# Recurrence-branch gate moved to token-major and into the recurrence generator, with earlier output-sum loads, a constant-fed PE warm-up, gain rows streamed on SP and a split final normalisation

A Trainium2 kernel in Tile, reviewed for correctness before it was run.

## The reference

~~~python
import jax, jax.numpy as jnp
from jax import lax
import numpy as np
D_MODEL = 2048
BATCH = 1
SEQ = 256
DEPTH = 2
CHUNK = 64
LEFT_CHUNKS = 8
BAND = (LEFT_CHUNKS + 1) * CHUNK
MAX_REL = 128
N_MEM = 256
MIX_WIDTH = D_MODEL
A_WIDTH = MIX_WIDTH // 2
A_HEADS = 8
A_HEAD_DIM = A_WIDTH // A_HEADS
B_WIDTH = MIX_WIDTH // 4
B_HEADS = 4
B_DV = B_WIDTH // B_HEADS
B_DK = B_DV // 2
B_KEY_WIDTH = B_HEADS * B_DK
GATE_RANK = 16
GATE_TAU = 16.0
M_WIDTH = MIX_WIDTH // 4
M_HEADS = 4
M_HEAD_DIM = M_WIDTH // M_HEADS
IN_SPLITS = (A_WIDTH, A_WIDTH, A_WIDTH, A_WIDTH,
             B_KEY_WIDTH, B_KEY_WIDTH, B_WIDTH, B_WIDTH, GATE_RANK,
             M_WIDTH, M_WIDTH)
IN_WIDTH = sum(IN_SPLITS)
VALUE_SPLITS = (2, 6)
DEEPNORM_ALPHA = (2.0 * DEPTH) ** 0.25
DEEPNORM_BETA = (8.0 * DEPTH) ** -0.25
LN_EPS = 1e-5
RMS_EPS = 1e-6
NEG_INF = -1e30
kernel_name = "hybrid_chunk_attn_gla_mem_deepnorm"
def layer_norm(x, g, b):
    xf = x.astype(jnp.float32)
    mu = jnp.mean(xf, axis=-1, keepdims=True)
    var = jnp.mean(jnp.square(xf - mu), axis=-1, keepdims=True)
    y = (xf - mu) * lax.rsqrt(var + LN_EPS) * g.astype(jnp.float32) + b.astype(jnp.float32)
    return y.astype(x.dtype)
def chunk_band_attention(q, k, v, rel_table):
    B, S, H, Dh = q.shape
    nc = S // CHUNK
    qc = q.reshape(B, nc, CHUNK, H, Dh)
    pad = ((0, 0), (LEFT_CHUNKS * CHUNK, 0), (0, 0), (0, 0))
    kp = jnp.pad(k, pad).reshape(B, nc + LEFT_CHUNKS, CHUNK, H, Dh)
    vp = jnp.pad(v, pad).reshape(B, nc + LEFT_CHUNKS, CHUNK, H, Dh)
    k_band = jnp.concatenate([kp[:, i:i + nc] for i in range(LEFT_CHUNKS + 1)], axis=2)
    v_band = jnp.concatenate([vp[:, i:i + nc] for i in range(LEFT_CHUNKS + 1)], axis=2)
    scores = jnp.einsum('bnqhd,bnkhd->bnhqk', qc, k_band).astype(jnp.float32) * (Dh ** -0.5)
    dist = jnp.arange(CHUNK)[:, None] + LEFT_CHUNKS * CHUNK - jnp.arange(BAND)[None, :]
    rel_idx = jnp.clip(dist, -MAX_REL, MAX_REL) + MAX_REL
    bias = rel_table[:, rel_idx].astype(jnp.float32)
    key_chunk = jnp.arange(nc)[:, None] - LEFT_CHUNKS + (jnp.arange(BAND) // CHUNK)[None, :]
    valid = key_chunk >= 0
    scores = jnp.where(valid[None, :, None, None, :], scores + bias[None, None], NEG_INF)
    p = jax.nn.softmax(scores, axis=-1).astype(v.dtype)
    out = jnp.einsum('bnhqk,bnkhd->bnqhd', p, v_band)
    return out.reshape(B, S, H, Dh)
def gla_chunk_recurrence(q, k, v, log_g):
    B, S, H, DK = q.shape
    DV = v.shape[-1]
    nc = S // CHUNK
    f32 = jnp.float32
    def to_chunks(t):
        return jnp.moveaxis(t.astype(f32).reshape(B, nc, CHUNK, H, t.shape[-1]), 1, 0)
    qs = to_chunks(q * (DK ** -0.5))
    ks, vs, gs = to_chunks(k), to_chunks(v), to_chunks(log_g)
    def step(state, inp):
        qc, kc, vc, gc = inp
        b = jnp.cumsum(gc, axis=1)
        decay = jnp.exp(-jnp.abs(b[:, :, None] - b[:, None, :]))
        attn = jnp.einsum('bihd,bjhd,bijhd->bhij', qc, kc, decay)
        o_intra = jnp.einsum('bhij,bjhv->bihv', attn, vc)
        o_inter = jnp.einsum('bihd,bhdv->bihv', qc * jnp.exp(b), state)
        b_last = b[:, -1]
        k_dec = kc * jnp.exp(b_last[:, None] - b)
        new_state = jnp.exp(b_last)[..., None] * state + jnp.einsum('bjhd,bjhv->bhdv', k_dec, vc)
        return new_state, o_intra + o_inter
    state0 = jnp.zeros((B, H, DK, DV), f32)
    _, out = lax.scan(step, state0, (qs, ks, vs, gs))
    return jnp.moveaxis(out, 0, 1).reshape(B, S, H, DV)
def memory_attention(q, mk, mv):
    s = jnp.einsum('bshd,bmhd->bhsm', q, mk).astype(jnp.float32) * (q.shape[-1] ** -0.5)
    p = jax.nn.softmax(s, axis=-1).astype(mv.dtype)
    return jnp.einsum('bhsm,bmhd->bshd', p, mv)
def hybrid_layer(x, mem, w_in, rel_table, gate_w, gate_b, gla_norm_g, w_mem_kv, w_out, ln_g, ln_b):
    B, S, _ = x.shape
    h = x @ w_in
    cuts = [int(c) for c in np.cumsum(IN_SPLITS)[:-1]]
    a_q, a_k, a_v, a_z, b_q, b_k, b_v, b_z, b_lr, m_q, m_z = jnp.split(h, cuts, axis=-1)
    heads_a = lambda t: t.reshape(B, S, A_HEADS, A_HEAD_DIM)
    y_a = chunk_band_attention(heads_a(a_q), heads_a(a_k), heads_a(a_v), rel_table).reshape(B, S, A_WIDTH)
    gate_logit = (b_lr @ gate_w + gate_b).astype(jnp.float32)
    log_g = jax.nn.log_sigmoid(gate_logit) / GATE_TAU
    heads_k = lambda t: t.reshape(B, S, B_HEADS, B_DK)
    o_b = gla_chunk_recurrence(heads_k(b_q), heads_k(b_k), b_v.reshape(B, S, B_HEADS, B_DV), heads_k(log_g))
    o_b = o_b * lax.rsqrt(jnp.mean(jnp.square(o_b), axis=-1, keepdims=True) + RMS_EPS) * gla_norm_g.astype(jnp.float32)
    y_b = o_b.reshape(B, S, B_WIDTH).astype(x.dtype)
    mkv = mem @ w_mem_kv
    mk, mv = jnp.split(mkv, 2, axis=-1)
    heads_m = lambda t: t.reshape(t.shape[0], t.shape[1], M_HEADS, M_HEAD_DIM)
    y_m = memory_attention(heads_m(m_q), heads_m(mk), heads_m(mv)).reshape(B, S, M_WIDTH)
    y = jnp.concatenate([y_a * jax.nn.silu(a_z), y_b * jax.nn.silu(b_z), y_m * jax.nn.silu(m_z)], axis=-1)
    out = y @ w_out
    return layer_norm(DEEPNORM_ALPHA * x + out, ln_g, ln_b)
def setup_inputs(seed: int = 0) -> dict:
    key = jax.random.key(seed)
    ks = jax.random.split(key, 12)
    f32 = jnp.float32
    x = jax.random.normal(ks[0], (BATCH, SEQ, D_MODEL), f32)
    mem = jax.random.normal(ks[1], (N_MEM, D_MODEL), f32)[None].repeat(BATCH, axis=0) \
        + 0.1 * jax.random.normal(ks[2], (BATCH, N_MEM, D_MODEL), f32)
    col_scale = jnp.concatenate([
        jnp.full((n,), DEEPNORM_BETA if i in VALUE_SPLITS else 1.0, f32) for i, n in enumerate(IN_SPLITS)])
    w_in = jax.random.normal(ks[3], (DEPTH, D_MODEL, IN_WIDTH), f32) * (D_MODEL ** -0.5) * col_scale
    a_rel_bias = 0.1 * jax.random.normal(ks[4], (DEPTH, A_HEADS, 2 * MAX_REL + 1), f32)
    b_gate_w = jax.random.normal(ks[5], (DEPTH, GATE_RANK, B_KEY_WIDTH), f32) * (GATE_RANK ** -0.5)
    b_gate_b = 0.1 * jax.random.normal(ks[6], (DEPTH, B_KEY_WIDTH), f32)
    b_norm_g = 1.0 + 0.02 * jax.random.normal(ks[7], (DEPTH, B_DV), f32)
    kv_scale = jnp.concatenate([jnp.ones((M_WIDTH,), f32), jnp.full((M_WIDTH,), DEEPNORM_BETA, f32)])
    w_mem_kv = jax.random.normal(ks[8], (DEPTH, D_MODEL, 2 * M_WIDTH), f32) * (D_MODEL ** -0.5) * kv_scale
    w_out = jax.random.normal(ks[9], (DEPTH, MIX_WIDTH, D_MODEL), f32) * (MIX_WIDTH ** -0.5) * DEEPNORM_BETA
    ln_g = 1.0 + 0.02 * jax.random.normal(ks[10], (DEPTH, D_MODEL), f32)
    ln_b = 0.02 * jax.random.normal(ks[11], (DEPTH, D_MODEL), f32)
    return {"x": x, "mem": mem, "w_in": w_in, "a_rel_bias": a_rel_bias, "b_gate_w": b_gate_w,
            "b_gate_b": b_gate_b, "b_norm_g": b_norm_g, "w_mem_kv": w_mem_kv, "w_out": w_out,
            "ln_g": ln_g, "ln_b": ln_b}
def reference(x, mem, w_in, a_rel_bias, b_gate_w, b_gate_b, b_norm_g, w_mem_kv, w_out, ln_g, ln_b):
    h = x
    for l in range(DEPTH):
        h = hybrid_layer(h, mem, w_in[l], a_rel_bias[l], b_gate_w[l], b_gate_b[l], b_norm_g[l],
                         w_mem_kv[l], w_out[l], ln_g[l], ln_b[l])
    return h
_drawn_inputs = setup_inputs
def setup_inputs(seed=0):
    import zlib
    import numpy as np
    out = dict(_drawn_inputs(seed))
    spreads = {}
    factors = {'mem': 7.456,
     'a_rel_bias': 8.0,
     'b_gate_w': 3.844,
     'b_gate_b': 8.0,
     'b_norm_g': 8.0,
     'w_mem_kv': 6.515}
    for name, (base, spread) in spreads.items():
        noise = np.random.default_rng([zlib.crc32(name.encode()), seed]).standard_normal(out[name].shape)
        drawn = base * np.exp(spread * noise) if base else spread * noise
        out[name] = __import__('jax').numpy.asarray(drawn.astype(out[name].dtype))
    for name, factor in factors.items():
        out[name] = (out[name] * factor).astype(out[name].dtype)
    return out
~~~

## The kernel before

This version passed the check below.

Parts that the change does not touch are left out, as marked.

~~~python
import math
from contextlib import ExitStack
import concourse.bass as bass
import concourse.tile as tile
from concourse import mybir
from concourse._compat import with_exitstack
F32 = mybir.dt.float32
F32R = mybir.dt.float32r
I32 = mybir.dt.int32
U8 = mybir.dt.uint8
AF = mybir.ActivationFunctionType
ALU = mybir.AluOpType
AX = mybir.AxisListType
P = 128
D = 2048
T = 256
L = 2
CH = 64
NEG = -1e30
ALPHA = (2.0 * L) ** 0.25
LN_EPS = 1e-5
RMS_EPS = 1e-6
SCALE = P ** -0.5
LEVELS = (32, 16, 8, 4, 2, 1)
VISITS = ((-1, 0), (1, 2), (3, 4), (5,))
PART_B = "WB" * 12
PART_A = "TW" * 16
QUARTERS = (3, 2)
OUT_B = ("BBBOBOBBKBKBOB", "BBKBKBKBKB")
OUT_A = ("TKTK" + "TO" * 10 + "OOO", "TK" * 4 + "TO" * 4 + "OOOO")
G_MK, G_MV, G_BQK, G_AQ0, G_AK0, G_AQ1, G_AK1, G_MQ, G_BZ, G_AZ0, G_AZ1, G_MZ, G_WO = range(13)
HI_AHEAD, LO_AHEAD, RAWS = 3, 2, 4
SUM_AHEAD = 10
ZEROS = 16
FILL = 5
AHEAD = 4000
class Load:
    def __init__(self, src, shape, home=None, quarter=None):
        self.src, self.shape, self.home, self.quarter = src, shape, home, quarter
        self.raw = self.hi = self.lo = self.room = None
        self.parts = None
        self.plus = None
        self.behind = None
@with_exitstack
def hybrid_trunk_kernel(
    ctx: ExitStack,
    tc: tile.TileContext,
    xT, memT, xn, w512, w256, w388, relw, gate_w, gate_b, norm_g, ln_g, ln_b,
    ident_d, lmask_d,
    out,
):
    nc = tc.nc
    pe, dve, act, pool, sp = nc.tensor, nc.vector, nc.scalar, nc.gpsimd, nc.sync
    ctx.enter_context(tc.manual_schedule(engines={mybir.EngineType.PE, mybir.EngineType.SP}))
    def enter(name, bufs=1, **kw):
        return ctx.enter_context(tc.tile_pool(name=name, bufs=bufs, **kw))
# ... lines 57 to 64 left out
    ps = psp.tile([P, 8, 512], F32, name="ps")
    uid = [0]
    def nm(s):
        uid[0] += 1
        return f"{s}_{uid[0]}"
    def mm(o, l, r, start, stop):
        pe.matmul(o, l, r, start=start, stop=stop, skip_group_check=True)
    def scratch(shape, dtype=F32):
        return sc.tile(shape, dtype, name=nm("sc"), tag="sc")
    def small(shape, tag, bufs=1):
        return sm.tile(shape, F32, name=nm(tag), tag=tag, bufs=bufs)
    def gated():
        return hd.tile([P, 2, T], F32, name=nm("sz"), tag="sz", bufs=2)
    waiting, active, aside, done, now = [], [], [], set(), [0]
    def step(among, e):
        among.remove(e)
# ... lines 81 to 83 left out
        else:
            among.append((e[0], now[0] + after))
    def tick():
        now[0] += 1
        for among in (aside, active):
            while among is active and waiting and len(active) < 2:
                active.append((waiting.pop(0), 0))
            for e in [e for e in among if e[1] <= now[0]]:
                step(among, e)
    def beside(gens):
        aside.extend((g, now[0] + 1) for g in gens)
    def finish(gens):
        while not all(g in done for g in gens):
            tick()
    free = [4, 5, 6, 7]
    def banks(n):
        while len(free) < n:
            yield 1
        return [free.pop(0) for _ in range(n)]
    def release(*bs):
        free.extend(bs)
    loads = []
    memq = [[] for _ in range(L)]
    xq = [[] for _ in range(L)]
    diff = [[] for _ in range(L)]
    def plan():
        for l in range(L):
            def keys(p):
                g = w512[l, G_MK].rearrange("(h q) p n -> q p h n", h=2)
                return Load(g[p // 2, :, :, p % 2 * 512:p % 2 * 512 + 512], (2, 512))
            def add_sums(b11, b12, b21, b22, n, pattern, beside):
                sums = []
                for q in range(len(b11)):
                    for k, d in enumerate(Load(None, (2, n)) for _ in range(4)):
                        d.sum = (q, k)
                        d.parts = [[(0, b11[q]), (1, b12[q])], [(2, b22[q])], [], [(3, b21[q])]][k]
                        sums.append(d)
                left = iter(sums)
                for c in pattern:
                    if c != "T":
                        loads.append(next(beside[c]))
                        continue
                    d = next(left)
                    d.at = len(loads)
                    if d.sum[0] and d.sum[1] < 2:
                        i = d.sum[0] * 4 - 4
                        d.behind = (sums[i + 2].at, sums[i + 1].at) if d.sum[1] == 0 else (sums[i + 3].at, sums[i + 2].at)
                    if d.sum[1] < 2:
                        early.append(d)
                    loads.append(d)
            def group(g, kp, n):
                loads.extend(Load(g[i], (kp, n)) for i in range(16 // kp))
            for p in range(8):
                if p % 2 == 0:
                    loads.append(Load(memT[p // 2], (4, T), "res" if l == 0 else None, (memq[l], p // 2)))
                loads.append(Load(w512[l, G_MV, p], (2, 512)))
                if p:
                    loads.append(keys(p - 1))
            loads.append(keys(7))
            for p in range(8):
                if l == 0 and p < 4:
                    loads.append(Load(xT[p], (4, T), "res", (xq[l], p)))
                if p == 4:
                    break
                loads.append(Load(w512[l, G_BQK, p], (4, 256)))
            stream = iter([Load(w512[l, g, p], (4, 256)) for g in (G_BQK, G_AQ0, G_AK0, G_AQ1) for p in range(8)][4:])
            b11, b12, b21, b22 = ([w388[l, n, 2 * q + k] for q in range(4)] for k, n in ((0, 0), (0, 1), (1, 0), (1, 1)))
            plain = iter([Load(b, (2, 388)) for b in b11 + b22 + b21])
            loads.extend(next(stream if c == "W" else plain) for c in PART_B)
            add_sums(b11, b12, b21, b22, 388, PART_A, dict(W=stream))
            group(w388[l, 2], 2, 388)
            loads.extend(stream)
            group(w388[l, 3], 2, 388)
            for g in (G_AK1, G_MQ, G_BZ, G_AZ0, G_AZ1, G_MZ):
                loads.extend(Load(w512[l, g, p], (4, 256)) for p in range(8))
            u, kq = [w512[l, G_WO + n] for n in range(2)], QUARTERS[l]
            b11, b12, b21, b22 = ([u[n][2 * q + k] for q in range(kq)] for k, n in ((0, 0), (0, 1), (1, 0), (1, 1)))
            last3 = [w256[l].rearrange("h q p n -> q p h n")[p // 2, :, :, p % 2 * 512:p % 2 * 512 + 512] for p in range(8)]
            plain = iter([Load(b, (2, 512)) for b in b11 + b22 + b21])
            kept = iter([Load(u[n][p], (2, 512)) for n in (1, 0) for p in range(2 * kq, 8)])
            others = iter([Load(w512[l, G_WO + 2, p], (2, 512)) for p in range(8)] +
                          ([] if l == L - 1 else [Load(b, (2, 512)) for b in last3]))
            beside = dict(B=plain, K=kept, O=others)
            loads.extend(next(beside[c]) for c in OUT_B[l])
            add_sums(b11, b12, b21, b22, 512, OUT_A[l], beside)
            if l == L - 1:
                for p, b in enumerate(last3):
                    home = ("asv", "mk", "mv", "qk", "qk")[p - 3] if p >= 3 else None
                    loads.append(Load(b, (2, 512), home))
                    if home:
                        loads[-1].room = p
    def operand():
        return opp.tile([P, 4, 2, T], F32R, name=nm("x"), tag="x")
    terms, rooms, early = [], [], []
    def room(p):
        if p == 3:
            rooms.append(opp.tile([P, 2, 2, 512], F32, name=nm("room"), tag="x"))
        return rooms[0][:, p - 3] if p < 5 else per.tile([P, 2, 512], F32, name=nm("raw"), tag=f"yr{p - 4}")
    def start_load(d):
        kp, n = d.shape
        if d.parts is not None:
            q, k = d.sum
            if q == k == 0:
                terms[:] = [pool_.tile([P, 2, n], F32, name=nm("term"), tag=tag) for pool_, tag in
                            ([(hd, "st"), (hd, "qb"), (hd, "term")] if n == 388 else [(per, "mk0"), (per, "mk1"), (per, "mv0")])] + [None]
            for i, src in d.parts:
                if i == 3:
                    terms[3] = wp.tile([P, kp, n], F32, name=nm("raw"), tag="raw")
# ... lines 192 to 196 left out
        else:
            d.raw = room(d.room) if d.room else wp.tile([P, kp, n], F32, name=nm("raw"), tag="raw")
        sp.dma_start(d.raw, d.src if len(d.src.shape) == 3 else d.src.rearrange("p (k n) -> p k n", k=kp))
    def weight_tiles(d):
        kp, n = d.shape
        if d.home in ("mk", "mv"):
            return [per.tile([P, kp, n], F32R, name=nm("w"), tag=f"{d.home}{i}") for i in range(2)]
        if d.home == "qk":
            return [hd.tile([P, kp, n], F32R, name=nm("w"), tag="qk", bufs=4) for i in range(2)]
        return per.tile([P, 2, kp, n], F32R, name=nm("w"), tag="asv").rearrange("p h k n -> h p k n")
    def high(d):
        if d.quarter:
            x = operand()
            d.quarter[0].append(x)
            d.hi, d.lo = x[:, :, 0], x[:, :, 1]
        elif d.home:
            d.hi, d.lo = weight_tiles(d)
        else:
            kp, n = d.shape
            d.hi = wp.tile([P, kp, n], F32R, name=nm("wh"), tag="wh", bufs=4)
        with tc.high_priority(AHEAD):
            if d.plus is not None:
                in_order(dve.tensor_tensor(d.raw, d.raw, d.plus, op=ALU.add))
            act.copy(d.hi, d.raw)
    def low(d):
        if d.lo is None:
            kp, n = d.shape
            d.lo = wp.tile([P, kp, n], F32R, name=nm("wl"), tag="wl", bufs=3)
        with tc.high_priority(AHEAD):
            in_order(dve.tensor_tensor(d.lo, d.raw, d.hi.bitcast(F32), op=ALU.subtract))
    def behind(instruction):
        tc.keep_in_program_order(instruction)
    def in_order(instruction):
        tc.stamp_issue_order_token(instruction.ins, "weights")
    at = dict(dma=0, hi=0, lo=0, use=0, sum=0)
    def raws(i):
        return sum(1 for d in loads[at["lo"]:i] if ringed(d))
    def ringed(d):
        return d.home != "res" and not d.room and (d.parts is None or d.sum[1] == 3)
    def advance(hi, lo):
        def dma(upto):
            while at["sum"] < len(early):
                d = early[at["sum"]]
                if d.at > at["lo"] + SUM_AHEAD or d.behind and (at["hi"] <= d.behind[0] or at["lo"] <= d.behind[1]):
                    break
                start_load(d)
                at["sum"] += 1
            while at["dma"] < min(upto, len(loads)):
                d = loads[at["dma"]]
                if ringed(d) and raws(at["dma"]) >= RAWS:
                    return
                if d not in early:
                    start_load(d)
                elif d.raw is None:
                    return
                at["dma"] += 1
        while at["hi"] < min(hi, len(loads)):
            dma(at["hi"] + 1)
            assert at["dma"] > at["hi"]
            high(loads[at["hi"]])
            at["hi"] += 1
            if at["lo"] < min(lo, at["hi"]):
                low(loads[at["lo"]])
                at["lo"] += 1
            dma(at["lo"] + RAWS + 3)
        while at["lo"] < min(lo, at["hi"]):
# ... lines 263 to 265 left out
    def take():
# ... lines 267 to 270 left out
        advance(u + 1 + HI_AHEAD, u + 1 + LO_AHEAD)
        return loads[u].hi, loads[u].lo
    def zeros(engine, n=512):
        z = wp.tile([P, 2, 512], F32R, name=nm("wh"), tag="wh", bufs=4)[:, 0, :n]
# ... lines 275 to 277 left out
    def later(instruction):
        sync = mybir.DependencyInfo(mybir.DependencyClass.Sync, mybir.DependencyReason.DATA)
        tc.add_manual_dep(instruction.ins, begun[0].name, sync, reason="behind the first weights")
    def begin():
        x, ws = loads[0], loads[1:3]
        xt = operand()
        x.quarter[0].append(xt)
        x.hi, x.lo = xt[:, :, 0], xt[:, :, 1]
        x.raw = res.rearrange("p t (s j n) -> p (t s) j n", s=2, j=4)[:, 0]
        for w in ws:
            w.raw = wp.tile([P, 2, 512], F32, name=nm("raw"), tag="raw")
            w.hi = wp.tile([P, 2, 512], F32R, name=nm("wh"), tag="wh", bufs=4)
            w.lo = wp.tile([P, 2, 512], F32R, name=nm("wl"), tag="wl", bufs=3)
        zero = zeros(dve, 256)
        whole = slice(None)
        first, second = slice(0, 256), slice(256, 512)
        for d, s in ((x, (whole, 0)), (ws[0], (whole,)), (x, (whole, slice(1, 4))), (ws[1], (whole,))):
            src = d.src if d is x else d.src.rearrange("p (k n) -> p k n", k=2)
            sp.dma_start(d.raw[s], src[s])
        parts = [(x, (whole, 0)), (ws[0], (whole, 0, first)), (ws[0], (whole, 0, second)), (ws[0], (whole, 1)), (x, (whole, 1)),
                 (x, (whole, 2)), (ws[1], (whole, 0)), (x, (whole, 3)), (ws[1], (whole, 1))]
        at["dma"] = 3
        for i in range(ZEROS):
            mm(ps[:, 2 + i % 2, :256], zero[:, :P], zero, True, True)
        for d, s in parts:
            cast = act.copy(d.hi[s], d.raw[s])
            dve.tensor_tensor(d.lo[s], d.raw[s], d.hi[s].bitcast(F32), op=ALU.subtract)
        begun.append(cast.ins)
        at["hi"] = at["lo"] = 3
    def stationary(a, w, x, j, start, stop):
        wh, wl = w
        hi, both = x[:, j, 0], x[:, j].rearrange("p h t -> p (h t)")
        for i in range(2):
            mm(ps[:, a + i], wh[:, i * P:(i + 1) * P], both, start, False)
        for i in range(2):
            mm(ps[:, a + i, T:], wl[:, i * P:(i + 1) * P], hi, False, stop)
    def moving(o, t, w, x, j, start, stop):
        wh, wl = w
        ts = slice(t * P, (t + 1) * P)
        mm(o, x[:, j, 0, ts], wh, start, False)
        mm(o, x[:, j, 1, ts], wh, False, False)
        mm(o, x[:, j, 0, ts], wl, False, stop)
    side = [0]
    def pair():
        side[0] = 2 - side[0]
        return side[0]
    def ws_pieces(l, put, after=None, first=None):
        for half in range(2):
            a = pair() if half or first is None else first
            for p in range(4):
# ... lines 328 to 336 left out
                yield
    def run(pieces, n=None):
        for _ in range(n) if n else iter(int, 1):
            if next(pieces, pieces) is pieces:
                return
    def differences(z0, z1, s24, s1, s3):
        a11, a21, a12, a22 = z0[:, :, :P], z0[:, :, P:], z1[:, :, :P], z1[:, :, P:]
        raw = hd.tile([P, 4, 2, P], F32, name=nm("raw"), tag="qb")
# ... lines 345 to 352 left out
    def x_differences(l, q, z0, z1):
        s24 = per.tile([P, 2, 2, 2, P], F32R, name=nm("s24"), tag=f"yr{q}")
# ... lines 355 to 362 left out
    def block(x, t, k):
        v = x[:, k * 2:k * 2 + 2, :, t * P:(t + 1) * P]
        return v[:, :, 0], v[:, :, 1]
    def plain_products(l, asv, n1, n2):
        for q in range(4):
            quarter(ps[:, 7, :388], block(xq[l][q], 0, 0), q == 0, False)
# ... lines 369 to 378 left out
        for q in range(4):
# ... lines 380 to 383 left out
            yield
    def sum_products(l, asv, n1, n2):
        q5, q7, q6, q4 = (ps[:, b, :388] for b in (4, 5, 6, 7))
        for q in range(4):
            s1, s2, s3, s4 = diff[l][q]
            for o, a in ((q5, s1), (q7, s3), (q6, s2), (q4, block(xq[l][q], 1, 1))):
# ... lines 390 to 399 left out
                yield
    def columned(v, kk, split, h=slice(0, 2)):
        return v[:, h, kk * 256:(kk + 1) * 256] if split else v[:, kk]
    def banked(o, split):
        return o.rearrange("p (h n) -> p h n", h=2) if split else o
    def as_pieces(x, n, put, split=False):
        a = pair()
        for p in range(8):
# ... lines 408 to 415 left out
            yield
    def total(dst, a, b, scale=1.0):
        act.mul(dst, b, scale)
        dve.scalar_tensor_tensor(dst, a, scale, dst, op0=ALU.mult, op1=ALU.add)
    def parts(hi, lo, src):
        act.copy(hi, src)
        dve.tensor_tensor(lo, src, hi.bitcast(F32), op=ALU.subtract)
# ... lines 423 to 436 left out
    def gla_inputs(l):
        gb = small([P, 2], "gb")
        ng = small([P, 1], "ng")
        raw = hd.tile([P, 256], F32, name=nm("gws"), tag="pairs0")
        for q in range(3):
            later(pool.dma_start(raw[32 * q:32 * q + 16], gate_w[l]))
            behind(act.copy(gw[32 * q:32 * q + 16], raw[32 * q:32 * q + 16]))
        behind(dve.tensor_tensor(gw[64:80], raw[64:80], gw[64:80].bitcast(F32), op=ALU.subtract))
        later(pool.dma_start(gb, gate_b[l]))
        later(pool.dma_start(ng, norm_g[l]))
        return gb, ng
    def gla(gb, ng, gq, gk, asv, yraw):
        gqf = gq.rearrange("p b t -> p (b t)")
        gkf = gk.rearrange("p b t -> p (b t)")
        pairs = [hd.tile([P, 4, CH], F32, name=nm("pairs"), tag=f"pairs{par}") for par in range(2)]
        chunks = lambda a: a.rearrange("p (g c) -> p g c", c=CH)
        pt, = yield from banks(1)
        for t in range(2):
            pe.transpose(ps[:16, pt, t * P:(t + 1) * P], asv[:, t, 0:16], ident)
        for q in (0, 2):
            act.copy(lrT[32 * q:32 * q + 16], ps[:16, pt, :T])
        dve.tensor_tensor(lrT[32:48], ps[:16, pt, :T], lrT[0:16].bitcast(F32), op=ALU.subtract)
        release(pt)
        yield 2
        pl, = yield from banks(1)
        for b in range(2):
            mm(ps[:, pl, b * T:(b + 1) * T], gw[:, b * P:(b + 1) * P], lrT, True, True)
        xx = scratch([P, 512])
        for b in range(2):
            act.activation(xx[:, b * T:(b + 1) * T], ps[:, pl, b * T:(b + 1) * T], AF.Identity, bias=gb[:, b:b + 1])
        release(pl)
        na = scratch([P, 512])
        dve.scalar_tensor_tensor(na, xx, -1.0, xx, op0=ALU.mult, op1=ALU.min)
        act.activation(na, na, AF.Exp)
# ... lines 471 to 476 left out
        qb = hd.tile([P, 2, 512], F32, name=nm("qb"), tag="qb")
# ... lines 478 to 508 left out
        st = hd.tile([P, 3, 2, P], F32, name=nm("st"), tag="st")
        for v, levels in enumerate(VISITS):
# ... lines 511 to 548 left out
            if last:
                for c in range(3):
                    src = ps[:, kv[c % 2]].rearrange("p (g c) -> p g c", c=P)[:, (c // 2) * 2:(c // 2) * 2 + 2]
                    if c == 0:
                        dve.tensor_copy(st[:, 0], src)
                    else:
                        for b in range(2):
                            dve.scalar_tensor_tensor(st[:, c, b], st[:, c - 1, b], elast[:, b * 4 + c:b * 4 + c + 1],
                                                     src[:, b], op0=ALU.mult, op1=ALU.add)
            release(*pb)
            if not last:
                ready = []
                for lev in VISITS[v + 1]:
                    dd = distance(lev)
                    yield 1
                    ready.append(decayed(dd))
                    yield 1
                yield 1
        yield 1
        on = [scratch([P, 4, P]) for _ in range(2)]
        ms = small([P, 8], "ms")
        sq = small([P, P], "sq")
        bx = yield from banks(4)
        by = bx[2:]
        place = lambda par, half: slice((par ^ half) * CH, (par ^ half) * CH + CH)
        for g in range(4):
            t, b = g // 2, g % 2
            for par in range(2):
                for half in range(2):
                    hs = slice(half * CH, (half + 1) * CH)
                    mm(ps[place(par, half), bx[half], g * P:(g + 1) * P], pairs[par][hs, g],
                       asv[hs, t, 16 + (2 * b + par) * P:16 + (2 * b + par + 1) * P], True, True)
        for odd, even in ((1, 2), (3, None)):
            for b in range(2):
                for c in (odd, even):
                    if c is not None:
                        for par in range(2):
                            rs = slice(par * 64, par * 64 + 64)
                            g = (c // 2) * 2 + b
                            mm(ps[place(par, c % 2), by[par], g * P:(g + 1) * P],
                               qe[rs, b * T + c * CH:b * T + (c + 1) * CH], st[rs, c - 1, b], True, True)
        for half in range(2):
            for par in range(2):
                hs = place(par, half)
                act.copy(on[par][hs], ps[hs, bx[half]].rearrange("p (g c) -> p g c", c=P))
                g0 = 0 if half else 2
                o = on[par][hs, g0:]
                dve.tensor_tensor(o, o, ps[hs, by[par]].rearrange("p (g c) -> p g c", c=P)[:, g0:], op=ALU.add)
        release(*bx)
        for par in range(2):
            for g in range(4):
                act.activation(sq, on[par][:, g], AF.Square, scale=1.0 / math.sqrt(P),
                               accum_out=ms[:, par * 4 + g:par * 4 + g + 1])
        yield 1
        rr = small([P, 8], "rr")
        rsqrt(rr, ms, 8, RMS_EPS)
        for par in range(2):
            dve.tensor_tensor(on[par], on[par], rr[:, par * 4:par * 4 + 4].unsqueeze(2).to_broadcast([P, 4, P]), op=ALU.mult)
        yield 4
        for par in range(2):
            pt, = yield from banks(1)
            for t in range(2):
                for b in range(2):
                    pe.transpose(ps[:, pt, b * T + t * P:b * T + (t + 1) * P], on[par][:, t * 2 + b], ident)
            y = yraw.rearrange("p (b e) (t h c) -> p e h b t c", e=2, t=2, h=2)[:, par]
            o = ps[:, pt].rearrange("p (b t h c) -> p h b t c", b=2, t=2, h=2)
            for half in range(2):
                act.activation(y[:, half], o[:, half ^ par], AF.Copy, scale=ng[:, 0:1])
            release(pt)
    def a_head(h, load_bias, bias, q, k, asv, y):
        if h + 2 < 8:
            load_bias(h + 2)
        pb, = yield from banks(1)
        mm(ps[:, pb, 0:128], q[:, 0:128], k[:, 0:128], True, True)
        mm(ps[:, pb, 128:384], q[:, 128:256], k, True, True)
        s = scratch([P, 384])
        dve.scalar_tensor_tensor(s, ps[:, pb, :384], SCALE, bias[h], op0=ALU.mult, op1=ALU.add)
        release(pb)
        mx = small([P, 2], "mx", 4)
        zs = small([P, 2], "zs", 4)
        own = (slice(0, 128), slice(128, 384))
        for t in range(2):
            dve.tensor_reduce(mx[:, t:t + 1], s[:, own[t]], AX.X, ALU.max, negate=True)
        for t in range(2):
            act.activation(s[:, own[t]], s[:, own[t]], AF.Exp, bias=mx[:, t:t + 1], accum_out=zs[:, t:t + 1])
# ... lines 634 to 652 left out
    def m_head(h, q, mk, mv, y):
# ... lines 654 to 678 left out
        ph, pl = scratch([P, 2, 256], F32R), scratch([P, 2, 256], F32R)
        parts(ph, pl, ps[:, pt].rearrange("p (m t) -> p m t", m=2))
        release(pt)
        yield 2
        po, = yield from banks(1)
        for m in range(2):
            vh, vl = (x[:, m, h * P:(h + 1) * P] for x in mv)
            mm(ps[:, po, 0:256], vh, ph[:, m], m == 0, False)
            mm(ps[:, po, 0:256], vl, ph[:, m], False, False)
            mm(ps[:, po, 0:256], vh, pl[:, m], False, m == 1)
        act.copy(y, ps[:, po, :256])
        release(po)
        yield 1
    def columns(n):
        return slice(n * 512, (n + 1) * 512)
    def add_residual(t, cs, acc, chunk):
        r = res[:, t, cs]
        dve.scalar_tensor_tensor(r, r, ALPHA, acc, op0=ALU.mult, op1=ALU.add)
        if chunk is not None:
            dve.bn_stats(stats[:, t, chunk], r)
    def gain_rows(l):
        rows = []
        for n in range(4):
            g, b = scratch([P, 512]), scratch([P, 512])
            pool.dma_start(g, ln_g[l:l + 1, columns(n)].to_broadcast([P, 512]))
            pool.dma_start(b, ln_b[l:l + 1, columns(n)].to_broadcast([P, 512]))
            rows.append((g, b))
        return rows
    def norm_between(l, x):
        mvt = small([P, 2, 2], "mvt")
        rstd = small([P, 2], "rstd")
        for t in range(2):
            dve.bn_aggr(mvt[:, t], stats[:, t, :4])
        rsqrt(rstd, mvt[:, :, 1], 2, LN_EPS)
        for q in range(4):
            for t in range(2):
                r = res[:, t, columns(q)]
                dve.tensor_scalar(r, r, mvt[:, t, 0:1], rstd[:, t:t + 1], op0=ALU.subtract, op1=ALU.mult)
            if q == 0:
                yield 2
        yield 4
        for q in range(4):
            o = operand()
            x.append(o)
            for j in range(0, 4, 2):
                pt, = yield from banks(1)
                z = gated()
                for jj in range(2):
# ... lines 727 to 748 left out
    def norm_vectors():
        pt, = yield from banks(1)
        pe.transpose(ps[:, pt, :P], lng, ident)
        act.copy(lnt, ps[:, pt, :32].rearrange("p (a k) -> p a k", a=2))
        release(pt)
    def last_norm(t, rows, chunks, shared):
        mvt = small([P, 2], f"mvt{t}")
        rstd = small([P, 1], f"rstd{t}")
        nmean = small([P, 2], f"nmean{t}")
        dve.bn_aggr(mvt, stats[:, t, :chunks])
        negate = lambda: dve.tensor_scalar(nmean[:, 0:1], mvt[:, 0:1], -1.0, None, op0=ALU.mult)
        rsqrt(rstd, mvt[:, 1:2], 1, LN_EPS, negate if shared else None)
        if shared:
            dve.scalar_tensor_tensor(nmean[:, 1:2], mvt[:, 1:2], LN_EPS, rstd, op0=ALU.add, op1=ALU.mult)
            pe.transpose(ps[:2, 6, :P], nmean, ident)
            row = small([2, P], "row")
            act.copy(row, ps[:2, 6, :P])
            for n in range(2):
                mm(ps[:, 4 + n], row, gbrow[:, columns(n)], False, True)
                r = res[:, t, columns(n)]
                act.activation(r, ps[:, 4 + n], AF.Copy, scale=rstd)
        for n in (2, 3) if shared else range(4):
            r = res[:, t, columns(n)]
            g, b = rows[n]
            dve.scalar_tensor_tensor(r, r, mvt[:, 0:1], g, op0=ALU.subtract, op1=ALU.mult)
            dve.scalar_tensor_tensor(r, r, rstd, b, op0=ALU.mult, op1=ALU.add)
            for c in (n, n - 2) if shared else (n,):
                sp.dma_start(out[t * P:(t + 1) * P, columns(c)], res[:, t, columns(c)])
    def out_unit(yq, ydiff, kq, rows):
        r11, r12, r21, r22 = (res[:, t, columns(n)] for t in range(2) for n in range(2))
        tmp = hd.tile([P, 512], F32, name=nm("tmp"), tag="term")
        x0 = pair()
        open_ = set()
        def first(b):
            new = b not in open_
            open_.add(b)
            return new
        def plain():
            for q in range(kq):
                quarter(ps[:, x0], block(yq[q], 0, 0), first(x0), False)
                if q == kq - 1:
                    act.copy(tmp, ps[:, x0])
# ... lines 791 to 838 left out
    res = per.tile([P, 2, D], F32, name="res")
    stats = per.tile([P, 2, 5, 6], F32, name="stats")
    eps = cst.tile([P, 2], F32, name="eps")
    ident = cst.tile([P, P], F32, name="ident")
    lmask = cst.tile([P, 6, CH], U8, name="lmask")
    eye = cst.tile([P, CH], F32, name="eye")
    lnt = cst.tile([P, 2, 16], F32, name="lnt")
    lng = cst.tile([P, P], F32, name="lng")
    gw = cst.tile([P, 256], F32R, name="gw")
    lrT = cst.tile([P, 256], F32R, name="lrT")
# ... lines 849 to 853 left out
    for l in range(L):
        last = l == L - 1
        mk = [per.tile([P, 4, T], F32R, name=nm("mk"), tag=f"mk{i}") for i in range(2)]
        mv = [per.tile([P, 2, 512], F32R, name=nm("mv"), tag=f"mv{i}") for i in range(2)]
# ... lines 858 to 886 left out
        gq = hd.tile([P, 2, T], F32, name=nm("gq"), tag="gq")
        gk = hd.tile([P, 2, T], F32, name=nm("gk"), tag="gk")
# ... lines 889 to 893 left out
        asv = per.tile([P, 2, 1552], F32, name=nm("asv"), tag="asv")
# ... lines 895 to 899 left out
        def heads(first=None):
            t = hd.tile([P, 4, T], F32, name=nm("qk"), tag="qk", bufs=4)
# ... lines 902 to 918 left out
        if l == 0:
            sp.dma_start(ident, ident_d)
            lm = hd.tile([P, 6, CH], I32, name="lm", tag="sz", bufs=2)
# ... lines 922 to 927 left out
        for c in PART_A:
            run(wide if c == "W" else narrow, 1)
        yraw = [per.tile([P, 4, T], F32, name=nm("yr"), tag=f"yr{i}") for i in range(4)]
        free[:] = [4, 5, 6, 7]
        def load_bias(h):
            bias[h] = hd.tile([P, 384], F32, name=nm("bias"), tag="bias", bufs=3)
            sp.dma_start(bias[h], relw[l, h])
        def add_heads(i):
            q, k = qk[i * 2:i * 2 + 2]
            gens.append([a_head(i * 4 + h, load_bias, bias, q[:, h], k[:, h], asv, yraw[1 + i][:, h]) for h in range(4)])
            waiting.extend(gens[-1])
        def residual():
            for t in range(2):
                for n in range(2):
                    cs = slice(n * 1024, n * 1024 + 1024)
                    sp.dma_start(res[:, t, cs], xn[t * P:(t + 1) * P, cs])
                    yield 3
        load_bias(0)
        load_bias(1)
        gens = [[gla(*gp, gq, gk, asv, yraw[0])]]
        others = [] if l else [residual(), norm_vectors()]
        beside(gens[0] + others)
        values(2)
        add_heads(0)
        run(wide)
        values(3)
        run(heads())
        add_heads(1)
        q = [hd.tile([P, 4, T], F32R, name=nm("mq"), tag="qk", bufs=4) for _ in range(2)]
        def put_mq(i, a, b):
            tmp = gated()
            total(tmp, a, b)
            parts(q[0][:, i:i + 2], q[1][:, i:i + 2], tmp)
        run(ws_pieces(l, put_mq))
        if l:
            others = [norm_residual(l - 1)]
            beside(others)
        gens.append([m_head(h, q, mk, mv, yraw[3][:, h]) for h in range(4)])
        waiting.extend(gens[-1])
        yq, ydiff = [], []
        def split_y(i, j):
            if j == 0:
                yq.append(operand())
            parts(yq[i][:, j:j + 2, 0], yq[i][:, j:j + 2, 1], yraw[i][:, j:j + 2])
        def cut_y(half, p):
            if half == 1 and p < 3:
                split_y(p + 1, 0)
                if p < 2:
                    split_y(p + 1, 2)
        for i in range(4):
            def gate(j, a, b):
                sz = gated()
                total(sz, a, b)
                act.activation(sz, sz, AF.Silu)
                finish(gens[i])
                dve.tensor_tensor(yraw[i][:, j:j + 2], sz, yraw[i][:, j:j + 2], op=ALU.mult)
                if i == 0:
                    split_y(0, j)
                elif i == 3 and j == 2:
                    split_y(3, 2)
                q = i - 1 if j == 2 else 2
                if 0 <= q < QUARTERS[l] and (j == 2 and i < 3 or j == 0 and i == 3):
                    finish(gens[min(i + 1, 3)])
                    s24, s13 = [hd.tile([P, 2, 2, 2, P], F32R, name=nm("s"), tag="qk", bufs=4) for _ in range(2)] if q < 2 else \
                        per.tile([P, 2, 2, 2, 2, P], F32R, name=nm("s"), tag="asv").rearrange("p a h s k t -> a p h s k t")
                    ydiff.append(differences(yraw[q][:, 0:2], yraw[q][:, 2:4], s24, s13[:, 0], s13[:, 1]))
            run(ws_pieces(l, gate, cut_y if i == 3 else None))
        finish([others[0]])
        if last:
            rows = gain_rows(l)
            gbrow = per.tile([2, 1024], F32, name="gbrow", tag="yr0")
            pool.dma_start(gbrow[0:1], ln_g[l:l + 1, :1024])
            pool.dma_start(gbrow[1:2], ln_b[l:l + 1, :1024])
        def put_out(n):
            def put(acc):
                for t in range(2):
                    add_residual(t, columns(n), acc[:, t], n)
            return put
        def others():
            yield from as_pieces(yq, 512, put_out(2))
            if not last:
                yield from as_pieces(yq, 512, put_out(3), True)
        sequences = dict(O=others(), **out_unit(yq, ydiff, QUARTERS[l], rows if last else None))
        for c in OUT_B[l] + OUT_A[l]:
            run(sequences[c], 1)
        run(sequences["O"])
        if not last:
            gens = [norm_between(l + 1, xq[l + 1])]
            beside(gens)
    d, c = side[0], pair()
    ws = []
# ... lines 1019 to 1098 left out
def kernel(**inputs):
# ... lines 1100 to 1103 left out
    args = [
        nc.dram_tensor(n, a.shape, mybir.dt.from_np(a.dtype), kind="ExternalInput").ap()
        for n, a in arrays.items()
    ]
    args.append(nc.dram_tensor("out", (T, D), F32, kind="ExternalOutput").ap())
# ... lines 1109 to 1113 left out
~~~

## The change

The z gate of the recurrence branch is now computed with activations stationary and 512 weight columns moving, so it lands token-major in two banks and takes one Silu. The recurrence generator pauses before its transposes, multiplies by that gate and writes `yraw[0]` already gated, in natural token order. Around this, the first output-sum operands are fetched as soon as memory attention has released its tiles. The warm-up matmuls read a built-in constant, the last layer's gain and bias rows are streamed by SP between pieces, and the final rank-2 correction runs in 256-column halves.

~~~diff
--- before.py
+++ after.py
@@ -29,10 +29,10 @@
 OUT_B = ("BBBOBOBBKBKBOB", "BBKBKBKBKB")
 OUT_A = ("TKTK" + "TO" * 10 + "OOO", "TK" * 4 + "TO" * 4 + "OOOO")
 G_MK, G_MV, G_BQK, G_AQ0, G_AK0, G_AQ1, G_AK1, G_MQ, G_BZ, G_AZ0, G_AZ1, G_MZ, G_WO = range(13)
 HI_AHEAD, LO_AHEAD, RAWS = 3, 2, 4
-SUM_AHEAD = 10
-ZEROS = 16
+SUM_AHEAD, FIRST_SUM_AHEAD = 10, 20
+ZEROS = 18
 FILL = 5
 AHEAD = 4000
 class Load:
     def __init__(self, src, shape, home=None, quarter=None):
@@ -107,10 +107,10 @@
     xq = [[] for _ in range(L)]
     diff = [[] for _ in range(L)]
     def plan():
         for l in range(L):
-            def keys(p):
-                g = w512[l, G_MK].rearrange("(h q) p n -> q p h n", h=2)
+            def keys(p, group=G_MK):
+                g = w512[l, group].rearrange("(h q) p n -> q p h n", h=2)
                 return Load(g[p // 2, :, :, p % 2 * 512:p % 2 * 512 + 512], (2, 512))
             def add_sums(b11, b12, b21, b22, n, pattern, beside):
                 sums = []
                 for q in range(len(b11)):
@@ -154,9 +154,9 @@
             group(w388[l, 2], 2, 388)
             loads.extend(stream)
             group(w388[l, 3], 2, 388)
             for g in (G_AK1, G_MQ, G_BZ, G_AZ0, G_AZ1, G_MZ):
-                loads.extend(Load(w512[l, g, p], (4, 256)) for p in range(8))
+                loads.extend(keys(p, g) if g == G_BZ else Load(w512[l, g, p], (4, 256)) for p in range(8))
             u, kq = [w512[l, G_WO + n] for n in range(2)], QUARTERS[l]
             b11, b12, b21, b22 = ([u[n][2 * q + k] for q in range(kq)] for k, n in ((0, 0), (0, 1), (1, 0), (1, 1)))
             last3 = [w256[l].rearrange("h q p n -> q p h n")[p // 2, :, :, p % 2 * 512:p % 2 * 512 + 512] for p in range(8)]
             plain = iter([Load(b, (2, 512)) for b in b11 + b22 + b21])
@@ -227,8 +227,9 @@
     def behind(instruction):
         tc.keep_in_program_order(instruction)
     def in_order(instruction):
         tc.stamp_issue_order_token(instruction.ins, "weights")
+    memory = []
     at = dict(dma=0, hi=0, lo=0, use=0, sum=0)
     def raws(i):
         return sum(1 for d in loads[at["lo"]:i] if ringed(d))
     def ringed(d):
@@ -236,9 +237,10 @@
     def advance(hi, lo):
         def dma(upto):
             while at["sum"] < len(early):
                 d = early[at["sum"]]
-                if d.at > at["lo"] + SUM_AHEAD or d.behind and (at["hi"] <= d.behind[0] or at["lo"] <= d.behind[1]):
+                ahead = FIRST_SUM_AHEAD if d.sum[0] == 0 and d.shape[1] == 512 and all(g in done for g in memory) else SUM_AHEAD
+                if d.at > at["lo"] + ahead or d.behind and (at["hi"] <= d.behind[0] or at["lo"] <= d.behind[1]):
                     break
                 start_load(d)
                 at["sum"] += 1
             while at["dma"] < min(upto, len(loads)):
@@ -287,9 +289,9 @@
         for w in ws:
             w.raw = wp.tile([P, 2, 512], F32, name=nm("raw"), tag="raw")
             w.hi = wp.tile([P, 2, 512], F32R, name=nm("wh"), tag="wh", bufs=4)
             w.lo = wp.tile([P, 2, 512], F32R, name=nm("wl"), tag="wl", bufs=3)
-        zero = zeros(dve, 256)
+        one = nc.const_aps.tensor(1.0, [P, 256], mybir.dt.bfloat16)
         whole = slice(None)
         first, second = slice(0, 256), slice(256, 512)
         for d, s in ((x, (whole, 0)), (ws[0], (whole,)), (x, (whole, slice(1, 4))), (ws[1], (whole,))):
             src = d.src if d is x else d.src.rearrange("p (k n) -> p k n", k=2)
@@ -297,9 +299,9 @@
         parts = [(x, (whole, 0)), (ws[0], (whole, 0, first)), (ws[0], (whole, 0, second)), (ws[0], (whole, 1)), (x, (whole, 1)),
                  (x, (whole, 2)), (ws[1], (whole, 0)), (x, (whole, 3)), (ws[1], (whole, 1))]
         at["dma"] = 3
         for i in range(ZEROS):
-            mm(ps[:, 2 + i % 2, :256], zero[:, :P], zero, True, True)
+            mm(ps[:, 2 + i % 2, :256], one[:, :P], one, True, True)
         for d, s in parts:
             cast = act.copy(d.hi[s], d.raw[s])
             dve.tensor_tensor(d.lo[s], d.raw[s], d.hi[s].bitcast(F32), op=ALU.subtract)
         begun.append(cast.ins)
@@ -444,9 +446,9 @@
         behind(dve.tensor_tensor(gw[64:80], raw[64:80], gw[64:80].bitcast(F32), op=ALU.subtract))
         later(pool.dma_start(gb, gate_b[l]))
         later(pool.dma_start(ng, norm_g[l]))
         return gb, ng
-    def gla(gb, ng, gq, gk, asv, yraw):
+    def gla(gb, ng, gq, gk, asv, yraw, gate):
         gqf = gq.rearrange("p b t -> p (b t)")
         gkf = gk.rearrange("p b t -> p (b t)")
         pairs = [hd.tile([P, 4, CH], F32, name=nm("pairs"), tag=f"pairs{par}") for par in range(2)]
         chunks = lambda a: a.rearrange("p (g c) -> p g c", c=CH)
@@ -569,29 +571,28 @@
         ms = small([P, 8], "ms")
         sq = small([P, P], "sq")
         bx = yield from banks(4)
         by = bx[2:]
-        place = lambda par, half: slice((par ^ half) * CH, (par ^ half) * CH + CH)
+        rows = lambda half: slice(half * CH, (half + 1) * CH)
         for g in range(4):
             t, b = g // 2, g % 2
             for par in range(2):
                 for half in range(2):
-                    hs = slice(half * CH, (half + 1) * CH)
-                    mm(ps[place(par, half), bx[half], g * P:(g + 1) * P], pairs[par][hs, g],
+                    hs = rows(half)
+                    mm(ps[rows(par ^ half), bx[half], g * P:(g + 1) * P], pairs[par][hs, g],
                        asv[hs, t, 16 + (2 * b + par) * P:16 + (2 * b + par + 1) * P], True, True)
         for odd, even in ((1, 2), (3, None)):
             for b in range(2):
                 for c in (odd, even):
                     if c is not None:
                         for par in range(2):
-                            rs = slice(par * 64, par * 64 + 64)
                             g = (c // 2) * 2 + b
-                            mm(ps[place(par, c % 2), by[par], g * P:(g + 1) * P],
-                               qe[rs, b * T + c * CH:b * T + (c + 1) * CH], st[rs, c - 1, b], True, True)
+                            mm(ps[rows(c % 2), by[par], g * P:(g + 1) * P],
+                               qe[rows(par), b * T + c * CH:b * T + (c + 1) * CH], st[rows(par), c - 1, b], True, True)
         for half in range(2):
             for par in range(2):
-                hs = place(par, half)
-                act.copy(on[par][hs], ps[hs, bx[half]].rearrange("p (g c) -> p g c", c=P))
+                hs = rows(half)
+                act.copy(on[par][hs], ps[rows(par ^ half), bx[half]].rearrange("p (g c) -> p g c", c=P))
                 g0 = 0 if half else 2
                 o = on[par][hs, g0:]
                 dve.tensor_tensor(o, o, ps[hs, by[par]].rearrange("p (g c) -> p g c", c=P)[:, g0:], op=ALU.add)
         release(*bx)
@@ -603,18 +604,22 @@
         rr = small([P, 8], "rr")
         rsqrt(rr, ms, 8, RMS_EPS)
         for par in range(2):
             dve.tensor_tensor(on[par], on[par], rr[:, par * 4:par * 4 + 4].unsqueeze(2).to_broadcast([P, 4, P]), op=ALU.mult)
-        yield 4
+        gate.append(None)
+        while len(gate) < 2:
+            yield 1
+        z = gate[1].rearrange("p t (b e d) -> p e (t b) d", e=2, d=P)
+        for par in range(2):
+            dve.tensor_tensor(on[par], on[par], z[:, par], op=ALU.mult)
+        yield 2
         for par in range(2):
             pt, = yield from banks(1)
             for t in range(2):
                 for b in range(2):
                     pe.transpose(ps[:, pt, b * T + t * P:b * T + (t + 1) * P], on[par][:, t * 2 + b], ident)
-            y = yraw.rearrange("p (b e) (t h c) -> p e h b t c", e=2, t=2, h=2)[:, par]
-            o = ps[:, pt].rearrange("p (b t h c) -> p h b t c", b=2, t=2, h=2)
-            for half in range(2):
-                act.activation(y[:, half], o[:, half ^ par], AF.Copy, scale=ng[:, 0:1])
+            y = yraw.rearrange("p (b e) t -> p e b t", e=2)[:, par]
+            act.activation(y, ps[:, pt].rearrange("p (b t) -> p b t", b=2), AF.Copy, scale=ng[:, 0:1])
             release(pt)
     def a_head(h, load_bias, bias, q, k, asv, y):
         if h + 2 < 8:
             load_bias(h + 2)
@@ -695,16 +700,17 @@
         r = res[:, t, cs]
         dve.scalar_tensor_tensor(r, r, ALPHA, acc, op0=ALU.mult, op1=ALU.add)
         if chunk is not None:
             dve.bn_stats(stats[:, t, chunk], r)
-    def gain_rows(l):
-        rows = []
+    def gain_rows(l, rows):
         for n in range(4):
-            g, b = scratch([P, 512]), scratch([P, 512])
-            pool.dma_start(g, ln_g[l:l + 1, columns(n)].to_broadcast([P, 512]))
-            pool.dma_start(b, ln_b[l:l + 1, columns(n)].to_broadcast([P, 512]))
-            rows.append((g, b))
-        return rows
+            pair_ = []
+            for a in (ln_g, ln_b):
+                pair_.append(scratch([P, 512]))
+                sp.dma_start(pair_[-1], a[l:l + 1, columns(n)].to_broadcast([P, 512]))
+                if a is ln_b:
+                    rows.append(pair_)
+                yield 2
     def norm_between(l, x):
         mvt = small([P, 2, 2], "mvt")
         rstd = small([P, 2], "rstd")
         for t in range(2):
@@ -763,11 +769,14 @@
             pe.transpose(ps[:2, 6, :P], nmean, ident)
             row = small([2, P], "row")
             act.copy(row, ps[:2, 6, :P])
             for n in range(2):
-                mm(ps[:, 4 + n], row, gbrow[:, columns(n)], False, True)
-                r = res[:, t, columns(n)]
-                act.activation(r, ps[:, 4 + n], AF.Copy, scale=rstd)
+                for h in range(2):
+                    cs = slice(h * 256, h * 256 + 256)
+                    mm(ps[:, 4 + n, cs], row, gbrow[:, columns(n)][:, cs], False, h == 1)
+                for h in range(2):
+                    cs = slice(h * 256, h * 256 + 256)
+                    act.activation(res[:, t, columns(n)][:, cs], ps[:, 4 + n, cs], AF.Copy, scale=rstd)
         for n in (2, 3) if shared else range(4):
             r = res[:, t, columns(n)]
             g, b = rows[n]
             dve.scalar_tensor_tensor(r, r, mvt[:, 0:1], g, op0=ALU.subtract, op1=ALU.mult)
@@ -943,9 +952,10 @@
                     sp.dma_start(res[:, t, cs], xn[t * P:(t + 1) * P, cs])
                     yield 3
         load_bias(0)
         load_bias(1)
-        gens = [[gla(*gp, gq, gk, asv, yraw[0])]]
+        z_gate = []
+        gens = [[gla(*gp, gq, gk, asv, yraw[0], z_gate)]]
         others = [] if l else [residual(), norm_vectors()]
         beside(gens[0] + others)
         values(2)
         add_heads(0)
@@ -963,8 +973,9 @@
             others = [norm_residual(l - 1)]
             beside(others)
         gens.append([m_head(h, q, mk, mv, yraw[3][:, h]) for h in range(4)])
         waiting.extend(gens[-1])
+        memory[:] = gens[-1]
         yq, ydiff = [], []
         def split_y(i, j):
             if j == 0:
                 yq.append(operand())
@@ -973,18 +984,27 @@
             if half == 1 and p < 3:
                 split_y(p + 1, 0)
                 if p < 2:
                     split_y(p + 1, 2)
-        for i in range(4):
+        def put_gate(acc):
+            while not z_gate:
+                tick()
+            z = hd.tile([P, 2, 512], F32, name=nm("z"), tag="qb")
+            act.activation(z, acc, AF.Silu)
+            z_gate.append(z)
+        run(as_pieces(xq[l], 512, put_gate, True))
+        for i in range(1, 4):
             def gate(j, a, b):
                 sz = gated()
                 total(sz, a, b)
                 act.activation(sz, sz, AF.Silu)
+                if i == 1 and j == 0:
+                    finish(gens[0])
+                    split_y(0, 0)
+                    split_y(0, 2)
                 finish(gens[i])
                 dve.tensor_tensor(yraw[i][:, j:j + 2], sz, yraw[i][:, j:j + 2], op=ALU.mult)
-                if i == 0:
-                    split_y(0, j)
-                elif i == 3 and j == 2:
+                if i == 3 and j == 2:
                     split_y(3, 2)
                 q = i - 1 if j == 2 else 2
                 if 0 <= q < QUARTERS[l] and (j == 2 and i < 3 or j == 0 and i == 3):
                     finish(gens[min(i + 1, 3)])
@@ -993,9 +1013,10 @@
                     ydiff.append(differences(yraw[q][:, 0:2], yraw[q][:, 2:4], s24, s13[:, 0], s13[:, 1]))
             run(ws_pieces(l, gate, cut_y if i == 3 else None))
         finish([others[0]])
         if last:
-            rows = gain_rows(l)
+            rows = []
+            beside([gain_rows(l, rows)])
             gbrow = per.tile([2, 1024], F32, name="gbrow", tag="yr0")
             pool.dma_start(gbrow[0:1], ln_g[l:l + 1, :1024])
             pool.dma_start(gbrow[1:2], ln_b[l:l + 1, :1024])
         def put_out(n):
~~~

## The check

The check is the build for the chip, then a run in the instruction-level simulator with its race detector on. The run must end, and the outputs must be finite and agree with the reference within bounds. The ways it can end:

A. it passes
B. a data race: two accesses to the same memory (SBUF, PSUM or DRAM) that nothing orders, a PSUM bank conflict among them
C. a semaphore race: a wait that different increments can meet, or an increment or clear that is not ordered with a wait and can change what the wait sees
D. deadlock or hang: instructions wait on each other for ever, whether the build finds the cycle, the simulator stops, or the run times out
E. NaN or inf turns up in an output or on the way
F. wrong values: finite, but they differ from the reference by more than the check allows
G. a read of memory that was never written or still holds another tile's data, or an access out of bounds
H. the build refuses the kernel: no space, an operand or instruction that the hardware rules do not allow, or a check of the builder such as low-precision accumulation
I. the chip stops the program with an error

## The review, before the run

**Gate layout.** `keys(p, g)` reads `(h q) p n -> q p h n`, so piece p holds both column halves for k-tiles 4(p//2)+2(p%2)+{0,1}. This is the layout `last3` already feeds to `as_pieces(..., True)`. BZ still contributes eight loads against eight takes, each 1024 floats per partition, so the rings keep their size.

Gate column h·256+i·128+d becomes b=h, e=i in `"p t (b e d) -> p e (t b) d"`. That is head 2b+par, the head used in the `asv` slice. The (t b) merge is legal because the t stride 512 equals 2·256. `on[par][:, g]` has g=2t+b, so the order matches.

**Recurrence rows.** Intra results for (par, half) sit at `rows(par ^ half)` of `bx[half]`, and ACT copies them to `rows(half)`. ACT copies that shift partitions already exist in the `lrT` code. Inter results for chunk c sit at `rows(c % 2)` of `by[par]`. For half 1, c=1,3 fill g=0..3; for half 0, c=2 fills g=2,3 and `g0`=2. No unwritten PSUM is read.

The Trainium skill's PSUM page says TensorE writes from different row tiles must not access the same bank and quadrant at the same time. Here `bx[half]` takes only row tile `half` and `by[par]` only row tile `par`. Transposes now yield natural token order, so the plain `y` write is right.

**Handshake.** `put_gate` ticks until `gate.append(None)`, then writes z. The generator releases its banks before that point and only yields while it waits. Its remaining needs do not depend on BZ, so both loops end. `finish(gens[0])` precedes `split_y(0, 0)` and the first `differences`.

**Tag "qb".** The order is the recurrence's `qb`, then z, then the `differences` raw. By code order, `qb`'s last use comes before the append, and z's last read comes before `finish(gens[0])` returns. All three are 1024 floats. One slot suffices.

**Scratch.** `on[0]` and `on[1]` now stay live until after BZ. Two active heads need about two or three tiles each at a code point. Eight were already held together by the old `gain_rows`, so the total should fit, although the pool size is not shown.

**Early sums.** The new tiles overlay `mk0`, `mk1` and `mv0`. The guard requires every generator in `memory` to be done. An empty or stale list also counts as done, so distance matters. When `memory` is set, 32 gate loads plus 14 or 10 OUT_B loads remain. The sum is therefore about 40 loads ahead, well beyond 20. When SP waits on a tile, its readers are already earlier in PE order.

**Warm-up.** Banks 2 and 3 now hold 128.0 instead of 0. The PSUM page says a starting matmul clears the written bits of the bank and overwrites; the visible accumulations there begin that way. Dropping `zero` only frees a `wh` slot. The constant lookup and its stride-0 slice are a small build risk.

**Gain rows.** Appends come at about ticks 3, 7, 11 and 15. Layer 1 has 30 output pieces before the tail. `out_unit` receives an empty list at call time, so an eager index or truth test in its hidden body would break. The lazy generators seen make that unlikely. The slots belong to finished heads, so SP cannot block in a cycle.

**Final norm.** Both halves accumulate with start False on disjoint columns, and the ACT reads follow in code. The stop flag on only the second half resembles `stationary`, which also stops only half a bank.

**Bank parity.** BZ now calls `pair()` once instead of twice, so the sides swap afterwards. `x0`, the O pieces and `d, c = side[0], pair()` are all relative. Successive reuse of one pair would only serialise.

Least trusted: that parity flip, together with the longer hold of `on`, because the layer-start bank choice and the pool size are hidden.

A 75%, B 3%, C 1%, D 6%, E 1%, F 6%, G 2%, H 5%, I 1%

Forecast: A.

## The result

The version passed the check. It also gave the right result on a Trainium2 chip.

## Why

The pass and the chip result settle the outcome. No run leaves a part out, so the reasons below are read from the code, and every slip named is not run.

**Recurrence rows.** Intra products go to `ps[rows(par ^ half), bx[half], ...]`. Both values of `par` share the bank `bx[half]` and the same columns, so only the partition half keeps them apart. The copy then names the same place, `ps[rows(par ^ half), bx[half]]`, and writes `on[par][rows(half)]`. Writing the matmul to `rows(half)` would have let `par` 1 overwrite `par` 0. Keeping `hs` as the copy's source would have given `par` 1 the intra product of `par` 0. Inter products go to `rows(c % 2)` of `by[par]`, and the add reads `ps[hs, by[par]]` with `hs = rows(half)`. In these products each bank receives one row tile only, which meets the rule on row tiles that the review cites.

**Gate layout.** `on[par]` has the token within tile t on its partitions and g = 2t + b on its free axis. The view `"p t (b e d) -> p e (t b) d"` gives the gate the same order and picks head 2b + par. Writing `(b t)` would have asked for an order that pairs token tiles with the wrong heads, and its strides (256 for b outside 512 for t) do not merge into one step. The gain `ng` is applied after the gate instead of before it. Both are elementwise factors, so only rounding can change.

**Handshake and the tag "qb".** The generator ends its reads of `qb` in code before `gate.append(None)`. `put_gate` writes `z` only after `while not z_gate`. The generator reads `z` only after `while len(gate) < 2`. `finish(gens[0])` in the gate of i = 1, j = 0 then stands before the first `differences`, which runs at i = 1, j = 2 and takes the next tile of this tag. The layer's 388-column sums also use "qb", and they come before the recurrence. A `finish(gens[0])` placed before the gate's pieces would never return, because the generator waits for the append that `put_gate` makes later in code.

**Early sums.** The terms take the tags `mk0`, `mk1` and `mv0`, which the memory heads read. In layer 1 the first sum stands eleven places after the last G_MZ load. With a reach of 20 it is allowed once `at["lo"]` is two places before the first G_MZ load. `at["lo"]` leads use by at most three, so that moment can fall while G_AZ1 is still being used. The line that finishes the memory heads, `finish(gens[min(i + 1, 3)])`, is reached in the gate of i = 2, j = 2, the second half of G_AZ1. Without `all(g in done for g in memory)` the term's load could therefore stand in code ahead of matmuls that still read `mk`. With the guard false, the reach falls back to 10, as before the change. An empty or stale `memory` does no harm: when it is set, the sum is still about 40 places ahead.

**Final norm.** The two halves write disjoint columns of one bank, both with `start` False, so neither clears the other's written bits. Both matmuls stand before both ACT reads, and Tile serialises same-bank pairs of two engines within one tensor, here `ps`.

**Warm-up.** Ones over 128 rows leave 128.0 in banks 2 and 3 where zeros stood. This is harmless as long as no real matmul adds onto those values before one with `start` set clears the bits there. The passing outputs agree with that.

**Not settled.** The size of the scratch pool, the place where `tick()` is called inside the pieces, and the first use of `rows` in `out_unit` lie in omitted lines. The pass shows that they work, but not with what margin.

## On a chip

The check's race detector looks for PSUM bank conflicts, such as ACT reading a bank and quadrant while PE writes it; the Trainium skill's "PSUM — Partial Sum Buffer" says the chip does not arbitrate this and reports an error with wrong data. A simulator pass alone still leaves the chip open. Here a Trainium2 run did give the right result, though nothing shown says how many runs were made.

## The review in hindsight

The forecast of A was right. Three steps carried it: mapping gate columns to head 2b+par, checking that "`qb`'s last use comes before the append", and the count that puts the first sum "about 40 loads ahead" when `memory` is set. The last closed the weak point of the guard, that an empty list counts as done.

There are small flaws. For the final norm the review says "the ACT reads follow in code", which gives the order but not what keeps ACT's first half from overlapping PE's second half in the same bank. Tile's same-bank serialisation was the missing line. The list for the tag "qb" leaves out the 388-column terms, `[(hd, "st"), (hd, "qb"), (hd, "term")]`, which are safe because they come earlier in the layer. The review checked the row tiles of `bx[half]` but did not say that `par ^ half` is also all that keeps two heads from overwriting each other there.

The place given the least trust, bank parity and the scratch count, rested on omitted lines and held.

## What to carry to other kernels

When a prefetch distance grows, find in code order the last read of the tiles that the new load displaces, and check that the guard forces it to be emitted first; check too what the guard says when its list is empty or stale. When two generators hand a tile to each other, write down append, write, read and next allocation of the tag in code order, and look for any `finish` that stands before the append. When a layout is straightened, follow every index from the matmul's output partition through the copy to the consumer, because a bank shared by two heads may be kept apart by the partition half alone.
